# A change to a kernel

A Trainium2 kernel in raw Bass. Each change is traced through the code before it is run; then its result is given, and at the end why.

## The inputs

From the reference program:

~~~python
D_MODEL = 1024
BATCH = 1
SEQ = 256
DEPTH = 2
D_FF = 2816
DN_HEADS = 4
DN_HEAD_DIM = 128
DN_KEY_DIM = DN_HEADS * DN_HEAD_DIM
DN_VAL_DIM = DN_HEADS * DN_HEAD_DIM
DN_CONV = 4
DN_CHUNK = 64
CV_CHANNELS = 512
CV_KERNEL = 31
MLA_HEADS = 4
MLA_Q_LORA = 384
MLA_KV_LORA = 256
MLA_NOPE = 128
MLA_ROPE = 64
MLA_V = 128
ATTN_BLOCK = 128
ROPE_THETA = 10000.0
N_BRANCHES = 3
DEEPNORM_ALPHA = (2 * DEPTH) ** 0.25
DEEPNORM_BETA = (8 * DEPTH) ** -0.25
NORM_EPS = 1e-5
IN_SIZES = (DN_KEY_DIM, DN_KEY_DIM, DN_VAL_DIM, DN_VAL_DIM, DN_HEADS, DN_HEADS,
            2 * CV_CHANNELS, MLA_Q_LORA, MLA_KV_LORA, MLA_ROPE, N_BRANCHES * D_MODEL)
D_IN = sum(IN_SIZES)
N_MIXERS = 2
CONV_WIDTH = 3
ATTN_GROUPS = ((128, 1), (512, 4), (2048, 16))
N_GROUPS = len(ATTN_GROUPS)
HEADS_PER_GROUP = 5
HEAD_DIM = 64
ATTN_WIDTH = N_GROUPS * HEADS_PER_GROUP * HEAD_DIM
N_EXPERTS = 8
TOP_K = 2
D_FF_EXPERT = 2816
RMS_EPS = 1e-6
N_EVEN = (DEPTH + 1) // 2
N_ODD = DEPTH // 2
def setup_inputs(seed=0):
    out = dict(first_inputs(seed))
    for name, value in second_inputs(seed + 1).items():
        if name != "x":
            out[name + "_2"] = value
    return out
def setup_inputs(seed=0):
    import zlib
    import numpy as np
    out = dict(_drawn_inputs(seed))
    spreads = {}
    factors = {'b_gate': 8.0,
     'dn_a_log': 2.888,
     'dn_norm_w': 18.223,
     'cv_glu_b': 7.794,
     'cv_dw_b': 6.033,
     'cv_ln_g': 8.0,
     'cv_ln_b': 8.0,
     'cv_b_pw2': 4.579,
     'mla_q_norm_w': 8.0,
     'mla_kv_norm_w': 8.0}
    for name, (base, spread) in spreads.items():
        noise = np.random.default_rng([zlib.crc32(name.encode()), seed]).standard_normal(out[name].shape)
        drawn = base * np.exp(spread * noise) if base else spread * noise
        out[name] = jnp.asarray(drawn.astype(out[name].dtype))
    for name, factor in factors.items():
        out[name] = (out[name] * factor).astype(out[name].dtype)
    return out
~~~

## The kernel

This version passes the check below. Parts that the changes do not touch are left out, as marked.

~~~python
from contextlib import ExitStack
import numpy as np
import concourse.bass as bass
from concourse import mybir
F32 = mybir.dt.float32
F32R = mybir.dt.float32r
I32 = mybir.dt.int32
ALU = mybir.AluOpType
ACT = mybir.ActivationFunctionType
AX = mybir.AxisListType
P = 128
SEQ, D, DEPTH = 256, 1024, 2
TT = SEQ // P
KD = D // P
FF, FSTEP = 2816, 256
NS = FF // FSTEP
FB = FSTEP // P
# ... lines 18 to 29 left out
PANEL = 512
KR_COLS, LAST_COLS = 192, 200
GATE_PANELS = 3 * D // PANEL
AH, AD, AG, AJ = 15, 64, 3, 5
AW = AH * AD
# ... lines 35 to 64 left out
SECOND_PANELS = (
# ... lines 66 to 77 left out
SECOND_COLUMNS, SECOND_ROWS = (1, 2, 3, 4, 5), (9, 10, 11, 12, 13)
# ... lines 79 to 86 left out
E_WIDTH, E_STEPS = 512, 6
# ... lines 88 to 90 left out
E_AT = (2 * DEPTH + 1) * NS
# ... lines 92 to 114 left out
def build(nc, a, out):
    with ExitStack() as ctx:
# ... lines 117 to 140 left out
        HT = sb("HT", [P, KD, SEQ])
        ffn_tmp = sb("ffn_tmp", [P, 2 * FB * SEQ])
# ... lines 143 to 167 left out
        small = sb("small", [P, 328])
# ... lines 169 to 177 left out
        banks = ctx.enter_context(nc.psum_tensor("banks", [P, 8, 512], F32))
# ... lines 179 to 183 left out
        gate_parts, up_parts, down_parts = parts(6144, 2048, KD, FSTEP), parts(10240, 2048, KD, FSTEP), parts(14336, 2048, FB, D)
        x_parts, unit_parts = parts(2048, 2048, KD, SEQ), parts(0, 512, FB, SEQ)
        last_down_parts, last_unit_parts = parts(6144, 2048, FB, D), parts(10240, 512, FB, SEQ)
        slot_x_parts, slot_unit_parts = parts(18432, 1024, KD, P), parts(20480, 512, E_WIDTH // P, P)
        def expert_shape(name):
            cols = expert_cols(int(name[1]))
# ... lines 190 to 198 left out
        def expert_parts(name):
            return [expert_high(name), expert_tile(name, True)]
# ... lines 201 to 306 left out
        gate_done, up_done, down_done = sem("gate_done"), sem("up_done"), sem("down_done")
        gate_high, up_high, down_high = sem("gate_high"), sem("up_high"), sem("down_high")
        gate_low, up_low, down_low = sem("gate_low"), sem("up_low"), sem("down_low")
        x_high, x_low = sem("x_high"), sem("x_low")
        unit_ready, unit_high = sem("unit_ready"), sem("unit_high")
        silu_done, act_ready, mod_used = sem("silu_done"), sem("act_ready"), sem("mod_used")
# ... lines 313 to 361 left out
        expert_used, expert_hi, expert_lo = gate_done, gate_high, gate_low
# ... lines 363 to 365 left out
        def expert_done(i, name, before=False):
            return i * E_LOADS + load_number(name) + 1 - (E_LOADS if before else 0)
        def expert_half(i, name, h, before=False):
            return E_BASE + expert_done(i, name, before) * 2 - 1 + h
# ... lines 370 to 380 left out
        def second_half(q):
            use, h = SECOND_SPLITS[q // 2], q % 2
            cols = SECOND_PANELS[use][1][0][4]
# ... lines 384 to 394 left out
        def _(sp):
# ... lines 396 to 399 left out
            def gate_load(gate, n, s):
                sp.wait_ge(gate_low, n + s + 1)
                sp.dma_start(gate_w[:], gate[:, :, columns(s % NS if isinstance(s, int) else s)]).then_inc(gate_in, 16)
            def up_load(up, n, s):
                sp.wait_ge(up_low, n + s + 1)
                sp.dma_start(up_w[:], up[:, :, columns(s % NS if isinstance(s, int) else s)]).then_inc(up_in, 16)
# ... lines 406 to 465 left out
            def panel_load(pieces, parity, l=None, use_name=None):
                at = 0
                for name, r0, nr, c0, cols in pieces:
                    k = -(-nr // P)
                    src = a[name][bass.ds(l, 1), r0:r0 + nr, c0:c0 + cols] if l is not None else a[name][0:1, r0:r0 + nr, c0:c0 + cols]
                    if nr % P:
                        dst = panel[parity][0:nr, at:at + cols]
                        src = src.rearrange("o p n -> p (o n)")
                    elif use_name == "rope_decay":
                        c = slice(0, KR_COLS) if cols == KR_COLS else slice(KR_COLS, LAST_COLS)
                        dst = v3(panel[parity], 0, k, LAST_COLS)[:, :, c]
                        src = src.rearrange("o (k p) n -> p (o k) n", p=P)
                    else:
                        dst = v3(panel[parity], at, k, cols)
                        src = src.rearrange("o (k p) n -> p (o k) n", p=P)
                    sp.dma_start(dst, src).then_inc(panel_in[parity], 16)
                    at += k * cols
            def split_load(pieces, use, l):
                name, r0, nr, c0, cols = pieces[0]
                src = a[name][bass.ds(l, 1), r0:r0 + nr, c0:c0 + cols].rearrange("o (k p) n -> p (o k) n", p=P)
                dst = v3(panel[use % 2], 0, KD, cols)
                for h, landed_half in enumerate((panel_in, panel_in_second)):
# ... lines 488 to 493 left out
            def second_split_load(pieces, use):
                name, r0, nr, c0, cols = pieces[0]
                src = a[name][0:1, r0:r0 + nr, c0:c0 + cols].rearrange("o (k p) n -> p (o k) n", p=P)
                dst = v3(panel[use % 2], 0, KD, cols)
                for h, landed_half in enumerate((panel_in, panel_in_second)):
                    if use in SECOND_COLUMNS and use >= 2:
                        sp.wait_ge(pair_done, DEPTH * 22 + 2 * (use - 2) + h + 1)
                    elif use in SECOND_ROWS and use - 2 in SECOND_ROWS and cols <= SECOND_PANELS[use - 2][1][0][4]:
# ... lines 502 to 506 left out
            def norm_loads(which, l):
                sp.dma_start(row_g[:], row(a[which + "_g"][bass.ds(l, 1), :])).then_inc(norm_in, 16)
                sp.dma_start(row_b[:], row(a[which + "_b"][bass.ds(l, 1), :])).then_inc(norm_in, 16)
# ... lines 510 to 535 left out
            for l in range(DEPTH):
# ... lines 537 to 543 left out
                for use, (use_name, pieces) in enumerate(MIXER_PANELS):
# ... lines 545 to 552 left out
                ffn_loads(of_layer("ffn2_w_gate", l), of_layer("ffn2_w_up", l), of_layer("ffn2_w_down", l), n + NS,
                          (mod[:, 1].rearrange("o (k p) n -> p (o k) n", p=P), l * 2 + 1), lambda: norm_loads("ln3", l))
            for use, (name, pieces) in enumerate(SECOND_PANELS):
# ... lines 556 to 563 left out
            first = [a[name][0, 0:1].rearrange("o (k p) n -> p (o k) n", p=P) for name in ("moe_w_gate_2", "moe_w_up_2")]
            c = slice(E_START[0], E_START[0] + E_WIDTH)
            second_panel_read(len(SECOND_PANELS))
            for h, landed_half in enumerate((expert_in, expert_in_second)):
                sp.dma_start(half_of(expert_tile("g0"), h), half_of(first[0], h)[:, :, c]).then_inc(landed_half[E_SLOT["g0"]], 16)
            sp.wait_ge(grow_done, 4)
            for h, landed_half in enumerate((expert_in, expert_in_second)):
                sp.dma_start(half_of(expert_tile("u0"), h), half_of(first[1], h)[:, :, c]).then_inc(landed_half[E_SLOT["u0"]], 16)
# ... lines 572 to 577 left out
            def expert_fetch(i, name, sources):
                s = int(name[1])
                source = sources["gud".index(name[0])]
                c = slice(E_START[s], E_START[s] + expert_cols(s))
                src = source[:, c.start // P:c.stop // P, :] if name[0] == "d" else source[:, :, c]
                for h, landed_half in enumerate((expert_in, expert_in_second)):
                    sp.wait_ge(expert_used, expert_half(i, E_AFTER[name], 1 if name in E_NARROW else h,
                                                        E_ORDER.index(E_AFTER[name]) >= E_ORDER.index(name)))
                    sp.dma_start(half_of(expert_tile(name), h), half_of(src, h)).then_inc(landed_half[E_SLOT[name]], 16)
            with sp.Fori(0, last_item) as i:
# ... lines 588 to 591 left out
                expert_fetch(i, "g0", following)
                expert_fetch(i, "d5", sources)
                expert_fetch(i, "u0", following)
# ... lines 595 to 604 left out
        def _(pool):
            def keep(tile, op, pattern, base, step, fill):
                pool.drain()
                nc.gpsimd.affine_select(out=tile, in_=tile, pattern=pattern, compare_op=op, fill=fill, base=base,
                                        channel_multiplier=step)
# ... lines 610 to 642 left out
            for l in range(DEPTH):
# ... lines 644 to 653 left out
                for first in (l * FFN_LAYER + NS, l * FFN_LAYER + FFN_LAYER)[:2 if l + 1 < DEPTH else 1]:
                    for i, half in enumerate((slice(0, KD // 2), slice(KD // 2, KD))):
                        pool.wait_ge(gate_high, first * 2 + i + 1)
                        last = nc.gpsimd.tensor_tensor(gate_parts[1][:, half, :], gate_w[:, half, :], gate_parts[0][:, half, :].bitcast(F32), ALU.subtract)
                    last.then_inc(gate_low, 1)
            pool.wait_ge(angle_ready, 1)
            nc.gpsimd.memset(band[:, 0, :, :], 0.0)
            keep(band[:, 0, 1, :], ALU.is_ge, [[1, P]], 0, -1, MASKED)
            for g in range(AG):
                for i in (0, 2):
# ... lines 664 to 669 stand in the diff
        def split_mm(out, w, x, start, stop):
            mm(out, w[0], x[0], start=start, stop=False)
            mm(out, w[0], x[1], start=False, stop=False)
            return mm(out, w[1], x[0], start=False, stop=stop)
        def ffn_in(bank, weights):
            for f in range(FB):
                for k in range(KD):
                    last = split_mm(banks[:, bank, f * SEQ:(f + 1) * SEQ], [w[:, k, f * P:(f + 1) * P] for w in weights],
                                    [v[:, k, :] for v in x_parts], k == 0, k == KD - 1)
            return last
        def ffn_gate(pe, n, s, ffn_in=ffn_in):
            pe.wait_ge(gate_low, n + s + 2)
            pe.wait_ge(silu_done, n + s + 1)
            ffn_in(4, gate_parts).then_inc(gate_done, 1)
# ... lines 684 to 692 left out
        def ffn_down_last(pe, n):
            for t in range(TT):
                for s, units, weights in ((NS - 2, unit_parts, down_parts), (NS - 1, last_unit_parts, last_down_parts)):
# ... lines 696 to 698 left out
                    for f in range(FB):
                        last = down_block(units, weights, f, t, False, s == NS - 1 and f == FB - 1)
                    if t == TT - 1:
                        last.then_inc(down_done, 1)
                    elif s == NS - 1:
                        last.then_inc(tile_done, 1)
        def ffn_down(pe, n, s, first=False, final=False, units=unit_parts, weights=down_parts, width=SEQ):
            pe.wait_ge(down_low, n + s + 2)
            pe.wait_ge(act_ready, n + s + 1)
            for f in range(FB):
# ... lines 709 to 717 stand in the diff
            ffn_down(pe, n, 0, first=True)
            with pe.Fori(2, NS - 1) as s:
                ffn_gate(pe, n, s)
                ffn_up(pe, n, s)
                ffn_down(pe, n, s - 1)
            ffn_gate(pe, n, NS - 1)
            ffn_up(pe, n, NS - 1)
            ffn_down_last(pe, n)
        def gather_pe(pe, i, in_halves=False):
            pe.wait_ge(pick_ready, i + 1)
            for b in range(KD):
                for t in range(TT):
                    last = mm(banks[:, 6 + b // 4, (b % 4) * P:(b % 4 + 1) * P], x_norm[:, t, b * P:(b + 1) * P], pick[:, t, :],
                              start=t == 0, stop=t == TT - 1)
# ... lines 732 to 750 stand in the diff
        def expert_turn_pe(pe, s, step):
            pe.wait_ge(unit_ready, step + 2)
            for f in range(expert_cols(s) // P):
                last = turn(banks[:, 3, f * P:(f + 1) * P], ffn_tmp[:, E_WIDTH + f * P:E_WIDTH + (f + 1) * P])
            last.then_inc(turned, 1)
        def expert_down_pe(pe, i, s, step, skipped=0):
            pe.wait_ge(act_ready, step + 1)
            w = expert_parts(f"d{s}")
# ... lines 759 to 762 left out
            if s == E_STEPS - 1:
                pe.wait_ge(expert_lo, expert_half(i, f"d{s}", 1))
# ... lines 765 to 769 left out
                last.then_inc(expert_used, 2 + skipped)
            else:
                for h in range(2):
                    pe.wait_ge(expert_lo, expert_half(i, f"d{s}", h))
# ... lines 774 to 776 left out
                    last.then_inc(expert_used, 1)
        def expert_pe(pe, i, final=False):
            at = E_AT + i * E_STEPS
            expert_gate_pe(pe, i, 1, at + 2)
# ... lines 781 to 788 left out
            for s in range(2, E_STEPS):
                expert_gate_pe(pe, i, s, at + s + 1)
                expert_turn_pe(pe, s - 1, at + s - 1)
                expert_up_pe(pe, i, s, at + s + 1)
                if s == E_STEPS - 2 and not final:
# ... lines 794 to 796 left out
            if not final:
                pe.wait_ge(x_low, (i + 1 + FFNS) * 2 + 2)
                expert_gate_pe(pe, i, 0, at + E_STEPS + 1)
            expert_down_pe(pe, i, E_STEPS - 1, at + E_STEPS - 1, 2 if final else 0)
            if not final:
# ... lines 802 to 804 left out
            if not final:
                pe.wait_ge(x_ready, SECOND_END[1] + i + 2)
            for t in range(TT):
                for c in range(2):
                    bank = banks[:, (2, 6)[t] + c, :]
                    mm(bank, weighT[:, t, :], slot_out[:, c * 512:(c + 1) * 512], start=True, stop=False)
                    last = mm(bank.rearrange("p (a b) -> p a b", a=4), weighT[:, t, :], slot_rest(c), start=False, stop=True)
                last.then_inc(scattered, 1)
        def spin(bank, n):
            for _ in range(n):
                mm(banks[:, bank, :], ident[:], level[:, 0:4, :].rearrange("p i c -> p (i c)"), start=True, stop=True)
        def mod_pe(pe, m, columns, blocks=range(24)):
            pe.wait_ge(mod_summed, m + 1)
            for i, b in enumerate(blocks):
# ... lines 819 to 839 left out
        act_fn = nc.scalar.activation
        def panel_high(act, n, s, landed_, done, tile, weights, high):
            act.wait_ge(landed_, (n + s) * 16 + 16)
            act.wait_ge(done, n + s + 1)
            for half in halves(tile):
                act_fn(weights[0][:, half, :], tile[:, half, :], ACT.Copy).then_inc(high, 1)
        def halves(tile):
            k = tile.shape[1] // 2
            return slice(0, k), slice(k, 2 * k)
        def gate_act(act, n, s):
            panel_high(act, n, s, gate_in, gate_done, gate_w, gate_parts, gate_high)
# ... lines 851 to 854 left out
        def turned_tile(t):
            bank = (6, 4)[t]
            return banks[:, bank:bank + 2, :].rearrange("p h (j c) -> p (h j) c", j=4)
        def turned_act(act, before):
            act.wait_ge(turned, before + 2)
            act_fn(x_parts[0][:, :, 0:P], turned_tile(0), ACT.Copy).then_inc(x_high, 1)
            for half, done in ((slice(0, 4), x_half), (slice(4, 8), x_high)):
                act.wait_ge(turned, before + 2 + half.stop // 4)
                act_fn(x_parts[0][:, half, P:], turned_tile(1)[:, half, :], ACT.Copy).then_inc(done, 1)
# ... lines 864 to 876 stand in the diff
                    gate_act(act, n, s + 1)
                    up_act(act, n, s + 1)
                    down_act(act, n, s)
# ... lines 880 to 888 stand in the diff
            tile, high = expert_tile(name), expert_high(name)
            at = E_ORDER.index(name) - 3
            whole = E_ORDER[at] in E_NARROW and name not in E_NARROW
            for h in which:
                half = halves(tile)[h]
                landed_half, base = ((expert_in, E_IN), (expert_in_second, [0] + [DEPTH] * 5))[h]
                act.wait_ge(landed_half[E_SLOT[name]], base[E_SLOT[name]] + (i * loads + own + extra) * 16 + 16)
                act.wait_ge(expert_used, expert_half(i, E_ORDER[at], 1 if whole else h, at < 0))
                act_fn(high[:, half, :], tile[:, half, :], ACT.Copy).then_inc(expert_hi, 1 if h else 1 + skipped)
        def expert_silu_act(act, i, s, step, width):
            act.wait_ge(expert_used, expert_half(i, f"g{s}", 1))
            act.wait_ge(unit_ready, step + 1)
            act_fn(ffn_tmp[:, 0:width], banks[:, 4, 0:width], ACT.Silu).then_inc(silu_done, 1)
        def expert_unit_act(act, s, step):
            blocks = expert_cols(s) // P
            act.wait_ge(turned, E_TURNED + step + 1 - E_AT)
            act_fn(slot_unit_parts[0][:, 0:blocks, :], banks[:, 3, 0:blocks * P].rearrange("p (f c) -> p f c", f=blocks),
                   ACT.Copy).then_inc(unit_high, 1)
        def expert_act(act, i, weigh_act, gathered_act, slots_act, last=False):
            at = E_AT + i * E_STEPS
# ... lines 909 to 919 left out
            final = E_STEPS - 1
            expert_silu_act(act, i, final, at + final, expert_cols(final))
            expert_unit_act(act, final - 1, at + final - 1)
            if not last:
                expert_high_act(act, i, "g0", which=(0,))
                act.wait_ge(expert_used, expert_half(i, f"u{final}", 1))
                x_high_act(act, slot_x_parts, P)
                expert_high_act(act, i, "g0", which=(1,))
            expert_high_act(act, i, f"d{final}", 2 if last else 0)
            expert_unit_act(act, final, at + final)
            if not last:
                expert_high_act(act, i, "u0")
                expert_silu_act(act, i, 0, at + E_STEPS, E_WIDTH)
            slots_act(i)
            if not last:
                expert_high_act(act, i + 1, "g1")
# ... lines 936 to 942 left out
        def ht_act(act, before, t):
            for half in range(2):
                act.wait_ge(turned, before + 2 * t + half + 1)
                act_fn(HT[:, 4 * half:4 * half + 4, t * P:(t + 1) * P],
                       banks[:, (6, 0)[t] + half, :].rearrange("p (b c) -> p b c", b=4), ACT.Copy).then_inc(ht_ready, 1)
        tt, ts, stt = nc.vector.tensor_tensor, nc.vector.tensor_scalar, nc.vector.scalar_tensor_tensor
# ... lines 949 to 952 left out
        def mod_vec(dve, m, j, cols):
            dve.wait_ge(mod_in, (m * MOD_UNITS + j) * 16 + 16)
            ts(mod_sum[:, cols], mod_w[:, 0, :], misc_col[:, 0:1], None, ALU.mult)
            for k in range(1, KD):
                dve.drain()
                stt(mod_sum[:, cols], mod_w[:, k, :], misc_col[:, k:k + 1], mod_sum[:, cols], ALU.mult, ALU.add)
            dve.drain().then_inc(mod_used, 1)
        def panel_low(dve, n, s, high, tile, weights, low):
            for i, half in enumerate(halves(tile)):
                dve.wait_ge(high, (n + s) * 2 + i + 1)
                last = tt(weights[1][:, half, :], tile[:, half, :], weights[0][:, half, :].bitcast(F32), ALU.subtract)
            last.then_inc(low, 1)
        def gate_vec(dve, n, s):
            panel_low(dve, n, s, gate_high, gate_w, gate_parts, gate_low)
        def up_vec(dve, n, s):
# ... lines 968 to 977 stand in the diff
            dve.wait_ge(x_half, f + 1)
            tt(x_parts[1][:, 0:4, P:], turned_tile(1)[:, 0:4, :], x_parts[0][:, 0:4, P:].bitcast(F32), ALU.subtract)
            dve.wait_ge(x_high, f * 2 + 2)
            tt(x_parts[1][:, 4:8, P:], turned_tile(1)[:, 4:8, :], x_parts[0][:, 4:8, P:].bitcast(F32), ALU.subtract).then_inc(x_low, 1)
        def unit_vec(dve, n, s, width):
            dve.wait_ge(silu_done, n + s + 2)
            dve.wait_ge(up_done, n + s + 2)
            tt(v3(ffn_tmp, FB * SEQ, width), ffn_tmp[:, 0:width], banks[:, 5, 0:width], ALU.mult).then_inc(unit_ready, 1)
        def ffn_vec(dve, n, m=None):
            def step(s, final=False):
                if not final:
                    gate_vec(dve, n, s + 1)
                if m is not None and not final:
                    mod_vec(dve, m, s + 1, bass.ds(s * MOD_COLS + MOD_COLS, MOD_COLS))
                elif m is not None:
                    mod_vec(dve, m, NS, slice(NS * MOD_COLS, 3 * D))
                    dve.drain().then_inc(mod_summed, 1)
                dve.drain()
                if final:
                    panel_low(dve, n, s, down_high, down_w, last_down_parts, down_low)
                unit_vec(dve, n, s, FB * SEQ)
                if not final:
                    up_vec(dve, n, s + 1)
                    down_vec(dve, n, s)
                units = last_unit_parts if final else unit_parts
                dve.wait_ge(unit_high, n + s + 1)
                tt(units[1], act_t, units[0].bitcast(F32), ALU.subtract).then_inc(act_ready, 1)
            up_vec(dve, n, 0)
            if m is not None:
                mod_vec(dve, m, 0, slice(0, MOD_COLS))
            gate_vec(dve, n, 1)
            unit_vec(dve, n, 0, FB * SEQ)
            up_vec(dve, n, 1)
            if m is not None:
                mod_vec(dve, m, 1, slice(MOD_COLS, 2 * MOD_COLS))
            down_vec(dve, n, 0)
            dve.wait_ge(unit_high, n + 1)
            tt(unit_parts[1], act_t, unit_parts[0].bitcast(F32), ALU.subtract).then_inc(act_ready, 1)
            with dve.Fori(1, NS - 1) as s:
                step(s)
            step(NS - 1, True)
        def expert_low_vec(dve, i, name, skipped=0, which=(0, 1)):
            tile, rest, high = expert_tile(name), expert_tile(name, True), expert_high(name)
            for h in which:
                half = halves(tile)[h]
                dve.wait_ge(expert_hi, (E_AT + expert_done(i, name)) * 2 - 1 + h)
                tt(rest[:, half, :], tile[:, half, :], high[:, half, :].bitcast(F32), ALU.subtract).then_inc(expert_lo, 1 if h else 1 + skipped)
        def expert_unit_vec(dve, i, s, step, width):
            dve.wait_ge(silu_done, step + 2)
            dve.wait_ge(expert_used, expert_half(i, f"u{s}", 1))
            tt(ffn_tmp[:, E_WIDTH:E_WIDTH + width], ffn_tmp[:, 0:width], banks[:, 5, 0:width], ALU.mult).then_inc(unit_ready, 1)
        def expert_rest_vec(dve, s, step):
            blocks = expert_cols(s) // P
            dve.wait_ge(unit_high, step + 1)
            tt(slot_unit_parts[1][:, 0:blocks, :], banks[:, 3, 0:blocks * P].rearrange("p (f c) -> p f c", f=blocks),
               slot_unit_parts[0][:, 0:blocks, :].bitcast(F32), ALU.subtract).then_inc(act_ready, 1)
        def expert_vec(dve, i, last=False):
            at = E_AT + i * E_STEPS
            expert_low_vec(dve, i, "u1")
            for s in range(1, E_STEPS - 1):
                expert_rest_vec(dve, s - 1, at + s - 1)
                if s == 1:
                    expert_low_vec(dve, i, "d0")
                expert_low_vec(dve, i, f"g{s + 1}")
                expert_unit_vec(dve, i, s, at + s, expert_cols(s))
                expert_low_vec(dve, i, f"u{s + 1}")
                expert_low_vec(dve, i, f"d{s}")
            final = E_STEPS - 1
            expert_rest_vec(dve, final - 1, at + final - 1)
            if not last:
                expert_low_vec(dve, i, "g0", which=(0,))
            expert_unit_vec(dve, i, final, at + final, expert_cols(final))
            if not last:
                x_low_vec(dve, i + FFNS + 1, slot_x_parts, P)
                expert_low_vec(dve, i, "g0", which=(1,))
            expert_low_vec(dve, i, f"d{final}", 2 if last else 0)
            expert_rest_vec(dve, final, at + final)
            if last:
                slots_vec(dve, i)
            else:
                expert_low_vec(dve, i, "u0")
                slots_vec(dve, i)
                expert_low_vec(dve, i + 1, "g1")
                expert_unit_vec(dve, i, 0, at + E_STEPS, E_WIDTH)
        def slots_vec(dve, i):
            for c in range(2):
                dve.wait_ge(slots_taken, USED_END + i * 2 + c + 1)
                last = tt(slot_rest(c), banks[:, c, :].rearrange("p (a b) -> p a b", a=4),
                          slot_out[:, c * 512:(c + 1) * 512].bitcast(F32).rearrange("p (a b) -> p a b", a=4), ALU.subtract)
            last.then_inc(slots_split, 1)
        def layer_norm(dve, m, scale, whole):
            for t in range(TT):
# ... lines 1070 to 1081 left out
                stt(H[:, t, :], H[:, t, :], moments[:, t, 0:1], row_g[:], ALU.subtract, ALU.mult)
# ... lines 1083 to 1090 left out
        def mixer_pe(pe, l):
# ... lines 1092 to 1101 left out
            def projection_half(use, first_pair, j):
                weights = half_ready(2 * SPLIT_USES.index(use) + j)
                bank = pair_bank(first_pair + j)
                for half in range(2):
                    for k in range(KD):
                        last = split_mm(bank[:, half * SEQ:(half + 1) * SEQ], [w[:, k, half * P:(half + 1) * P] for w in weights],
                                        [v[:, k, :] for v in x_parts], k == 0, k == KD - 1)
# ... lines 1109 to 1112 left out
            def turn_tile(t, bank):
                pe.wait_ge(norm_done, l * 6 + 2 + t + 1)
                for half in range(2):
                    for j in range(4):
                        b = 4 * half + j
                        last = turn(banks[:, bank + half, j * P:(j + 1) * P], H[:, t, b * P:(b + 1) * P])
                    last.then_inc(turned, 1)
            def project_tile(tile, j, t):
                for half in range(2):
                    c = (2 * j + half) * P
                    for k in range(KD):
                        last = mm(banks[:, 4 + j, half * SEQ + t * P:half * SEQ + (t + 1) * P], tile[:, k, c:c + P],
                                  HT[:, k, t * P:(t + 1) * P], start=k == 0, stop=k == KD - 1)
# ... lines 1126 to 1145 left out
            def row_halves(use, bank):
                for h in range(2):
                    weights = half_ready(2 * SPLIT_USES.index(use) + h)
                    for t in range(TT):
                        for j in range(4):
                            k = 4 * h + j
                            last = split_mm(banks[:, bank + t, :], [v[:, k, t * P:(t + 1) * P] for v in x_parts],
# ... lines 1153 to 1158 left out
            for t in range(TT):
                for k in range(KD):
                    last = mm(small_bank[:, LAST_COLS * t:LAST_COLS * (t + 1)], HT[:, k, t * P:(t + 1) * P], tile[:, k, :],
# ... lines 1162 to 1168 left out
            for which in range(2):
                for t in range(TT):
                    for h in range(HEADS):
                        last = turn(banks[:, 2 * which + t, h * HD:(h + 1) * HD], conv[:, 4 * which + h, t * P:(t + 1) * P])
# ... lines 1173 to 1266 left out
            def out_pair(bank, tile, src, kb, j):
                out_half(bank, tile, src, kb, j, 0)
                out_half(bank, tile, src, kb, j, 1).then_inc(y_done, 1)
# ... lines 1270 to 1302 left out
            for b in range(QB + KVB):
                bank = (0, 0, 1, 2, 2)[b]
# ... lines 1305 to 1401 left out
        def mixer_act(act, l):
# ... lines 1403 to 1406 left out
            def high(q):
# ... lines 1408 to 1427 left out
            copy(x_parts[0], HT[:]).then_inc(half_high, 1)
# ... lines 1429 to 1547 left out
            for b in range(QB + KVB):
                bank, at = (0, 0, 1, 2, 2)[b], (0, SEQ, 0, 0, SEQ)[b]
# ... lines 1550 to 1583 left out
        def mixer_vec(dve, l):
# ... lines 1585 to 1588 left out
            def low(first, last):
                for q in range(first, last):
                    raw_, rest, high = mix_half(q)
                    dve.wait_ge(half_high, l * MIX_SPLITS + q + 2)
                    tt(rest, raw_, high.bitcast(F32), ALU.subtract).then_inc(half_low, 1)
            dve.wait_ge(half_high, l * MIX_SPLITS + 1)
            tt(x_parts[1], HT[:], x_parts[0].bitcast(F32), ALU.subtract).then_inc(mix_low, 1)
# ... lines 1596 to 1724 left out
            tt(inv8, one(ident[:]).to_broadcast([P, TT * HEADS, P]), inv8, ALU.subtract).then_inc(inv_start, 1)
# ... lines 1726 to 1740 left out
            for i in range(5):
                for t in range(TT):
# ... lines 1743 to 1747 left out
                    tt(f, f, banks[:, t, :], ALU.subtract).then_inc(step_done, 1)
# ... lines 1749 to 1781 left out
            for c in range(4):
                t, r = c // 2, slice((c % 2) * CHUNK, (c % 2 + 1) * CHUNK)
                if c:
                    dve.wait_ge(read_done, l * 3 + c)
                    tt(v_new[r, t, :, :].rearrange("p h c -> p (h c)"), u_tok[r, t, :, :].rearrange("p h c -> p (h c)"),
                       banks[r, 0, :], ALU.subtract).then_inc(v_new_ready, 1)
# ... lines 1788 to 1823 left out
            for t in range(TT):
                q = banks[:, 3, t * SEQ:(t + 1) * SEQ].rearrange("p (h c) -> p h c", h=HEADS)
                k = lora[:, t, QL + KVL:704].rearrange("p (o c) -> p o c", o=1)
                for heads, src, dsts in ((HEADS, q, (q_rot[:, t, :, :],)), (1, k, (k_rot[:, t, 0:1, :], k_rot[:, t, 1:2, :]))):
# ... lines 1828 to 1837 left out
                    for dst in dsts:
                        tt(dst[:, :, 0:HALF], part_[0], part_[1], ALU.subtract)
# ... lines 1840 to 1867 left out
        FFNS = 2 * DEPTH + 1
        PAIRS, TAKEN = DEPTH * 22, DEPTH * 23
        @block.tensor
        def _(pe):
            for s in (gate_done, up_done, down_done):
# ... lines 1873 to 1879 left out
            for l in range(DEPTH):
# ... lines 1881 to 1887 left out
                ffn_pe(pe, n + NS, l * 2 + 1)
# ... lines 1889 to 1915 left out
            for j in range(2):
                for half in range(2):
                    c = (2 * j + half) * P
                    for k in range(KD):
                        last = mm(banks[:, 4 + j, half * SEQ:(half + 1) * SEQ], tile[:, k, c:c + P], HT[:, k, :],
# ... lines 1921 to 1946 left out
            ffn_pe(pe, FFN2, FFNS - 1)
            norm_pe(2)
            tile = v3(panel_ready(8), 0, KD, PANEL)
            for t in range(TT):
                for k in range(KD):
                    last = mm(banks[:, 4 + t, 0:PANEL], HT[:, k, t * P:(t + 1) * P], tile[:, k, :], start=k == 0, stop=k == KD - 1)
                last.then_inc(pair_done, 1)
            pe.wait_ge(mix_low, DEPTH + 2)
            for use in SECOND_ROWS:
                i = 2 * (use - 8)
                cols = SECOND_PANELS[use][1][0][4]
                if i >= 4:
                    pe.wait_ge(pair_taken, TAKEN + 8 + i - 2)
                for h in range(2):
                    weights = second_half_ready(2 * SECOND_SPLITS.index(use) + h)
                    for t in range(TT):
                        for j in range(4):
                            k = 4 * h + j
                            last = split_mm(banks[:, 4 + (i + t) % 4, 0:cols], [v[:, k, t * P:(t + 1) * P] for v in second_x_parts],
# ... lines 1966 to 1981 left out
            for h in range(AH):
# ... lines 1983 to 1987 left out
                r, b = slice((h % 2) * AD, (h % 2 + 1) * AD), h // 2
# ... lines 1989 to 2028 left out
            for t in range(TT):
                for k in range(KD):
                    last = mm(banks[:, 6, t * NE:(t + 1) * NE], HT[:, k, t * P:(t + 1) * P], router[:, k, :], start=k == 0, stop=k == KD - 1)
# ... lines 2032 to 2034 left out
            for t in range(TT):
                mm(banks[:, 7, t * NE:(t + 1) * NE], prefix[:], chosen[:, t, :], start=True, stop=t == 0)
                if t:
                    mm(banks[:, 7, t * NE:(t + 1) * NE], ones[:], chosen[:, 0, :], start=False, stop=True)
            for t in range(TT):
                mm(banks[:, 7, 16:16 + NE], ones[:], chosen[:, t, :], start=t == 0, stop=t == TT - 1)
            mm(banks[:, 6, 0:P], ones[:], prefix[:], start=True, stop=True).then_inc(counted, 1)
            spin(5, 10)
# ... lines 2043 to 2049 stand in the diff
            expert_pe(pe, last_item, True)
        @block.scalar
        def _(act):
            act.drain().then_inc(silu_done, 1)
            act.wait_ge(setup_turned, 1)
            act_fn(mod_bias[:], banks[:, 3, 0:P], ACT.Copy)
            act_fn(misc_col[:, 0:8], banks[:, 3, P:P + 8], ACT.Silu)
            act_fn(misc_col[:, 8:32], banks[:, 3, P + 8:P + 32], ACT.Copy)
            act_fn(small[:, 320:324], banks[:, 3, 160:164], ACT.Copy).then_inc(col_ready, 1)
            for l in range(DEPTH):
# ... lines 2060 to 2073 left out
                gate_act(act, n + NS, 0)
                std_act(act, l * LN_LAYER + 2, LN_EPS, [1])
                turned_act(act, l * 12 + 8)
                ffn_act(act, n + NS)
                std_act(act, l * LN_LAYER + 3, 4 * LN_EPS, [0])
                if l + 1 < DEPTH:
                    act.wait_ge(down_done, n + 2 * NS + 1)
# ... lines 2081 to 2096 left out
            def norm_act(j):
                for q in (0, 2):
                    act.wait_ge(turned, 4 * (NORMS + j) + q + 1)
                    for half in range(2):
                        b = 2 * q + half
                        last = act_fn(HT[:, b, :], banks[:, 4 + q, half * SEQ:(half + 1) * SEQ], ACT.Identity,
# ... lines 2103 to 2105 left out
            def norm_high_act(j):
                for q in range(4):
# ... lines 2108 to 2110 left out
                    for half in range(2):
                        b = 2 * q + half
                        last = act_fn(x_parts[0][:, b, :], banks[:, 4 + q, half * SEQ:(half + 1) * SEQ], ACT.Identity,
                                      scale=mod_scale[:, b:b + 1], bias=mod_col[:, 24 * j + b:24 * j + b + 1])
                    if q % 2:
                        last.then_inc(x_high, 1)
# ... lines 2117 to 2120 left out
            def second_high(q):
# ... lines 2122 to 2126 left out
                first = 2 * len(SECOND_COLUMNS)
                if q >= first + 3:
                    rows_free(act, SECOND_SPLITS[(q - 3) // 2], (q - 3) % 2)
                elif 3 <= q < first:
# ... lines 2131 to 2133 left out
            def second_x_high(j):
                act.wait_ge(ht_ready, 4 * (DEPTH + 1 + j))
                act_fn(second_x_parts[0], HT[:], ACT.Copy).then_inc(half_high, 1)
# ... lines 2137 to 2156 left out
            for i in range(12):
# ... lines 2158 to 2167 left out
                cols = min(PANEL, 2 * AW - PANEL * use) if i < 8 else AW // 2
                dst = a_qk[:, t, use * PANEL:use * PANEL + cols] if i < 8 else a_v[:, t, (use - 4) * cols:(use - 3) * cols]
                act_fn(dst, banks[:, 4 + i % 4, 0:cols], ACT.Copy).then_inc(pair_taken, 1)
            def blocks_act(dst, bank, q):
                if q < 3:
                    return act_fn(dst[:, 2 * q:2 * q + 2, :], banks[:, bank, :].rearrange("p (a b) -> p a b", a=2), ACT.Copy)
                act_fn(dst[:, 6, :], banks[:, bank, 0:SEQ], ACT.Copy)
                return act_fn(dst[0:AW % P, 7, :], banks[0:AW % P, bank, SEQ:], ACT.Copy)
# ... lines 2176 to 2193 left out
            def gathered_blocks(blocks):
                for b in blocks:
                    last = act_fn(HT[:, b, 0:P], banks[:, 6 + b // 4, (b % 4) * P:(b % 4 + 1) * P], ACT.Identity,
# ... lines 2197 to 2202 left out
            def slots_act(i):
                act.wait_ge(down_done, i + FFNS * NS + 2)
                act_fn(slot_out[:, 0:512], banks[:, 0, :], ACT.Copy).then_inc(slots_taken, 1)
                act.wait_ge(expert_used, expert_half(i, "d5", 1))
# ... lines 2207 to 2210 left out
            expert_high_act(act, -1, "g0")
            expert_high_act(act, -1, "u0", 2)
            act.wait_ge(plan_ready, 1)
            last_item = act.value_load(plan[0:1, ITEMS:ITEMS + 1], min_val=3, max_val=ITEMS - 2)
            for h, half in enumerate(halves(HT)):
# ... lines 2216 to 2220 left out
                act_fn(slot_x_parts[0][:, half, :], HT[:, half, 0:P], ACT.Copy).then_inc(x_high, 1)
            expert_high_act(act, 0, "g1")
            expert_silu_act(act, -1, 0, E_AT, E_WIDTH)
            with act.Fori(0, last_item) as i:
# ... lines 2225 to 2228 left out
        def _(dve):
            for s in (gate_low, up_low, down_low, unit_ready, mod_used):
# ... lines 2231 to 2245 left out
            for l in range(DEPTH):
# ... lines 2247 to 2253 left out
                layer_norm(dve, l * LN_LAYER + 1, 2 * ALPHA, (down_done, n + NS + 1))
# ... lines 2255 to 2257 left out
                ffn_vec(dve, n + NS, l * 2 + 1)
# ... lines 2259 to 2287 left out
            def second_low(first, last):
                for q in range(first, last):
                    raw_, rest, high = second_half(q)
                    dve.wait_ge(half_high, DEPTH * MIX_SPLITS + q + (2 if q < 2 * len(SECOND_COLUMNS) else 3))
                    tt(rest, raw_, high.bitcast(F32), ALU.subtract).then_inc(half_low, 1)
            def second_x_low(j):
                dve.wait_ge(half_high, DEPTH * MIX_SPLITS + (1 if j == 0 else 2 + 2 * len(SECOND_COLUMNS)))
                tt(second_x_parts[1], HT[:], second_x_parts[0].bitcast(F32), ALU.subtract).then_inc(mix_low, 1)
            second_x_low(0)
            second_low(0, 3)
            for g in (1, 2):
# ... lines 2299 to 2302 left out
                ts(hot, hot, 1.0, -MASKED, ALU.subtract, ALU.mult)
# ... lines 2304 to 2310 left out
            for i in range(4):
                two = slice(2 * i, 2 * i + 2)
# ... lines 2313 to 2325 left out
            for i in range(4):
                two = slice(2 * i, 2 * i + 2)
# ... lines 2328 to 2338 left out
            dve.wait_ge(x_high, (FFNS - 1) * 2 + 1)
            norm_vec(1, (0, 1))
            dve.drain()
            x_low_vec(dve, FFNS - 1)
# ... lines 2343 to 2347 left out
            dve.wait_ge(down_done, FFN2 + NS + 1)
# ... lines 2349 to 2354 left out
            for t in range(TT):
# ... lines 2356 to 2369 left out
                tt(dst[:, :, 0:HALF], p0, p1, ALU.subtract)
                tt(dst[:, :, HALF:], p2, p3, ALU.add).then_inc(a_rotated, 1)
            dve.wait_ge(setup_done, 1)
            def blocks_vec(dst, bank, q):
                if q < 3:
                    return nc.vector.tensor_copy(dst[:, 2 * q:2 * q + 2, :], banks[:, bank, :].rearrange("p (a b) -> p a b", a=2))
                nc.vector.tensor_copy(dst[:, 6, :], banks[:, bank, 0:SEQ])
                return nc.vector.tensor_copy(dst[0:AW % P, 7, :], banks[0:AW % P, bank, SEQ:])
# ... lines 2378 to 2389 left out
            for t in range(TT):
                own = a_neg[:, t * AH:(t + 1) * AH]
                low = a_low[:, t * AJ:(t + 1) * AJ]
                nc.vector.tensor_reduce(low, own.rearrange("p (g j) -> p j g", g=AG), AX.X, ALU.min)
                dve.drain()
                tt(a_up[:, t * AH:(t + 1) * AH].rearrange("p (g j) -> p g j", g=AG), low.rearrange("p (o j) -> p o j", o=1).to_broadcast([P, AG, AJ]),
                   own.rearrange("p (g j) -> p g j", g=AG), ALU.subtract)
# ... lines 2397 to 2412 left out
            for t in range(TT):
                for i, heads in enumerate((8, AH - 8)):
                    c = slice(8 * i * AD, (8 * i + heads) * AD)
# ... lines 2416 to 2451 left out
            tt(r_exp, r_second, r_first, ALU.subtract).then_inc(route_exp, 1)
# ... lines 2453 to 2465 left out
            for step, src, dst in ((1, passes, more), (2, more, end_item), (4, end_item, more)):
                dve.drain()
                nc.vector.tensor_copy(dst[:, 0:step], src[:, 0:step])
                tt(dst[:, step:], src[:, step:], src[:, 0:NE - step], ALU.add)
# ... lines 2470 to 2472 left out
            tt(first_item, end_item, passes, ALU.subtract)
# ... lines 2474 to 2477 left out
            def pick_expert(out_, src):
                tt(item_tmp, item_hot, by_expert(src), ALU.mult)
                dve.drain()
                nc.vector.tensor_reduce(out_, item_tmp, AX.X, ALU.add)
# ... lines 2482 to 2494 left out
            tt(item_pass, count_up[:, 0:ITEMS], item_pass, ALU.subtract)
# ... lines 2496 to 2501 left out
                for t in range(TT):
                    last = ts(weigh[:, t, :], count_up, mod_sum[:, bass.ds(256 + t * ITEMS + i, 1)], None, ALU.is_equal)
                last.then_inc(weigh_ready, 1)
            def pick_vec(i):
                for t in range(TT):
                    last = ts(pick[:, t, :], count_up, mod_sum[:, bass.ds(256 + t * ITEMS + i, 1)], None, ALU.is_equal)
                last.then_inc(pick_ready, 1)
            dve.drain().then_inc(sum_done, 2)
# ... lines 2510 to 2515 stand in the diff
            nc.vector.reciprocal(r_w1, r_w1)
            dve.drain()
            tt(r_exp, r_exp, r_w1, ALU.mult)
            tt(r_hot1, r_hot1, wide(r_w1, TT, NE), ALU.mult)
            dve.drain()
# ... lines 2521 to 2536 stand in the diff
                    b = (2, 6)[t]
                    stt(experts_sum[:, t, :], banks[:, b:b + 2, :].rearrange("p b c -> p (b c)"), mod_sum[:, bass.ds(288 + t * ITEMS + i, 1)],
                        experts_sum[:, t, :], ALU.mult, ALU.add).then_inc(sum_done, 1)
            with dve.Fori(0, last_item) as i:
                expert_vec(dve, i)
                sum_vec(i)
                weigh_vec(i + 1)
                pick_vec(i + 2)
# ... lines 2545 to 2578 left out
~~~

## The check

Each version is built for the chip and then run in the instruction-level simulator with its race detector on. The run must end, and the outputs must be finite and agree with the reference within bounds. A version can fail by a data race, a semaphore race, a deadlock, NaN or inf, wrong values, a read of memory that it has not written, or a refusal by the build. The simulator fills memory that was never written with NaN and refuses most reads of bytes that still belong to an earlier tile. The race detector takes semaphore waits and drains, with what follows from them, as order. Queue order serves between TensorE's matmuls and transposes, except in the row-tile case below; on another engine it does not order a compute instruction's write after an earlier compute instruction's read, whatever the distance. It also counts as data races, when nothing orders them, two engines on one PSUM bank and 32-partition quadrant, reads included; two matmuls from different row tiles of one tiling mode into one bank and quadrant; and two Pool instructions in which different Q7 cores both read or both write the same 16 partitions, the cores being counted from each operand's start partition. A wait on an engine's compute instruction covers its earlier compute instructions. Most reads of SBUF or PSUM bytes last written under another tensor's name are refused, padding included.

## Change 1, to the kernel above

~~~diff
--- before.py
+++ after.py
@@ -664,6 +664,7 @@
                     keep(band[:, g, i, :], ALU.is_ge, [[-1, P]], 0, 1, MASKED)
             pool.drain().then_inc(setup_done, 1)
         mm = nc.tensor.matmul
+        FIRST_BANK = 1
         def turn(out, tile):
             k = tile.shape[0]
             return nc.tensor.transpose(out, tile, ident[0:k, 0:k])
@@ -709,9 +710,23 @@
                 for t in range(width // P):
                     last = down_block(units, weights, f, t, first and f == 0, final and f == FB - 1)
             last.then_inc(down_done, 1)
+        def ffn_gate_first(pe, n, x_done):
+            pe.wait_ge(gate_low, n + 2)
+            pe.wait_ge(silu_done, n + 1)
+            pe.wait_ge(x_high, x_done)
+            high, low = gate_parts
+            for f in range(FB):
+                out_, cols = banks[:, FIRST_BANK, f * SEQ:(f + 1) * SEQ], slice(f * P, (f + 1) * P)
+                for k in range(KD):
+                    mm(out_, high[:, k, cols], x_parts[0][:, k, :], start=k == 0, stop=False)
+                    mm(out_, low[:, k, cols], x_parts[0][:, k, :], start=False, stop=False)
+                if f == 0:
+                    pe.wait_ge(x_low, x_done)
+                for k in range(KD):
+                    last = mm(out_, high[:, k, cols], x_parts[1][:, k, :], start=False, stop=k == KD - 1)
+            last.then_inc(gate_done, 1)
         def ffn_pe(pe, n, f):
-            pe.wait_ge(x_low, f * 2 + 2)
-            ffn_gate(pe, n, 0)
+            ffn_gate_first(pe, n, f * 2 + 2)
             ffn_up(pe, n, 0)
             ffn_gate(pe, n, 1)
             ffn_up(pe, n, 1)
@@ -732,19 +747,30 @@
                 if in_halves and b == KD // 2 - 1:
                     last.then_inc(gathered, 1)
             last.then_inc(gathered, 1)
-        def expert_in_pe(pe, i, name, bank, skipped=0, first=False):
+        def expert_gate_first(pe):
+            high, low = expert_parts("g0")
+            for h in range(2):
+                pe.wait_ge(expert_lo, expert_half(-1, "g0", h))
+                pe.wait_ge(x_high, FFNS * 2 + h + 1)
+                for k in range(KD // 2 * h, KD // 2 * (h + 1)):
+                    mm(banks[:, 4, :], slot_x_parts[0][:, k, :], high[:, k, :], start=k == 0, stop=False)
+                    mm(banks[:, 4, :], slot_x_parts[0][:, k, :], low[:, k, :], start=False, stop=False)
+            for h in range(2):
+                pe.wait_ge(x_low, FFNS * 2 + h + 1)
+                for k in range(KD // 2 * h, KD // 2 * (h + 1)):
+                    last = mm(banks[:, 4, :], slot_x_parts[1][:, k, :], high[:, k, :], start=False, stop=k == KD - 1)
+                last.then_inc(expert_used, 1)
+        def expert_in_pe(pe, i, name, bank, skipped=0):
             w = expert_parts(name)
             cols = expert_cols(int(name[1]))
             for h in range(2):
                 pe.wait_ge(expert_lo, expert_half(i, name, h))
-                if first:
-                    pe.wait_ge(x_low, FFNS * 2 + h + 1)
                 for k in range(KD // 2 * h, KD // 2 * (h + 1)):
                     last = split_mm(banks[:, bank, 0:cols], [v[:, k, :] for v in slot_x_parts], [v[:, k, :] for v in w], k == 0, k == KD - 1)
                 last.then_inc(expert_used, 1 if h else 1 + skipped)
-        def expert_gate_pe(pe, i, s, step, first=False):
+        def expert_gate_pe(pe, i, s, step):
             pe.wait_ge(silu_done, step)
-            expert_in_pe(pe, i, f"g{s}", 4, first=first)
+            expert_in_pe(pe, i, f"g{s}", 4)
         def expert_up_pe(pe, i, s, step, skipped=0):
             pe.wait_ge(unit_ready, step)
             expert_in_pe(pe, i, f"u{s}", 5, skipped)
@@ -864,13 +890,13 @@
         def x_high_act(act, x=x_parts, width=SEQ):
             for half in halves(HT):
                 act_fn(x[0][:, half, :], HT[:, half, 0:width], ACT.Copy).then_inc(x_high, 1)
-        def silu_act(act, n, s, width):
+        def silu_act(act, n, s, width, bank=4):
             act.wait_ge(gate_done, n + s + 2)
             act.wait_ge(unit_ready, n + s + 1)
-            act_fn(ffn_tmp[:, 0:width], banks[:, 4, 0:width], ACT.Silu).then_inc(silu_done, 1)
+            act_fn(ffn_tmp[:, 0:width], banks[:, bank, 0:width], ACT.Silu).then_inc(silu_done, 1)
         def ffn_act(act, n):
-            def step(s, final=False):
-                silu_act(act, n, s, FB * SEQ)
+            def step(s, first=False, final=False):
+                silu_act(act, n, s, FB * SEQ, FIRST_BANK if first else 4)
                 if final:
                     panel_high(act, n, s, down_in, gate_done, down_w, last_down_parts, down_high)
                 else:
@@ -880,9 +906,10 @@
                 act.wait_ge(unit_ready, n + s + 2)
                 act_fn((last_unit_parts if final else unit_parts)[0], act_t, ACT.Copy).then_inc(unit_high, 1)
             up_act(act, n, 0)
-            with act.Fori(0, NS - 1) as s:
+            step(0, first=True)
+            with act.Fori(1, NS - 1) as s:
                 step(s)
-            step(NS - 1, True)
+            step(NS - 1, final=True)
         def expert_high_act(act, i, name, skipped=0, which=(0, 1)):
             loads, own = slot_loads(name)
             extra = 1 if E_SLOT[name] in (E_SLOT["g0"], E_SLOT["u0"]) else 0
@@ -968,10 +995,13 @@
             panel_low(dve, n, s, up_high, up_w, up_parts, up_low)
         def down_vec(dve, n, s):
             panel_low(dve, n, s, down_high, down_w, down_parts, down_low)
+        def x_low_half(dve, f, i, x=x_parts, width=SEQ):
+            half = halves(HT)[i]
+            dve.wait_ge(x_high, f * 2 + i + 1)
+            tt(x[1][:, half, :], HT[:, half, 0:width], x[0][:, half, :].bitcast(F32), ALU.subtract).then_inc(x_low, 1)
         def x_low_vec(dve, f, x=x_parts, width=SEQ):
-            for i, half in enumerate(halves(HT)):
-                dve.wait_ge(x_high, f * 2 + i + 1)
-                tt(x[1][:, half, :], HT[:, half, 0:width], x[0][:, half, :].bitcast(F32), ALU.subtract).then_inc(x_low, 1)
+            for i in range(2):
+                x_low_half(dve, f, i, x, width)
         def turned_vec(dve, f):
             dve.wait_ge(x_high, f * 2 + 1)
             tt(x_parts[1][:, :, 0:P], turned_tile(0), x_parts[0][:, :, 0:P].bitcast(F32), ALU.subtract).then_inc(x_low, 1)
@@ -2043,7 +2073,8 @@
             pe.wait_ge(plan_ready, 1)
             last_item = pe.value_load(plan[0:1, ITEMS:ITEMS + 1], min_val=3, max_val=ITEMS - 2)
             gather_pe(pe, 0, True)
-            expert_gate_pe(pe, -1, 0, E_AT + 1, True)
+            pe.wait_ge(silu_done, E_AT + 1)
+            expert_gate_first(pe)
             expert_up_pe(pe, -1, 0, E_AT + 1, 2)
             with pe.Fori(0, last_item) as i:
                 expert_pe(pe, i)
@@ -2510,6 +2541,7 @@
             last_item = dve.value_load(plan[0:1, ITEMS:ITEMS + 1], min_val=3, max_val=ITEMS - 2)
             pick_vec(0)
             expert_low_vec(dve, -1, "g0")
+            x_low_half(dve, FFNS, 0, slot_x_parts, P)
             dve.wait_ge(route_exp, 2)
             ts(r_w1, r_exp, 1.0, None, ALU.add)
             dve.drain()
@@ -2521,16 +2553,16 @@
             tt(r_hot2, r_hot2, wide(r_exp, TT, NE), ALU.mult)
             dve.drain()
             tt(v3(small, 256, TT, NE), r_hot1, r_hot2, ALU.add)
-            dve.drain()
+            x_low_half(dve, FFNS, 1, slot_x_parts, P)
+            expert_low_vec(dve, -1, "u0", 2)
+            expert_low_vec(dve, 0, "g1", which=(0,))
             for t in range(TT):
                 pick_expert(item_gate[:, t, :], route[:, t * NE:(t + 1) * NE])
-            dve.drain()
-            x_low_vec(dve, FFNS, slot_x_parts, P)
-            expert_low_vec(dve, -1, "u0", 2)
+                if t == 0:
+                    expert_low_vec(dve, 0, "g1", which=(1,))
+                    expert_unit_vec(dve, -1, 0, E_AT, E_WIDTH)
             weigh_vec(0)
             pick_vec(1)
-            expert_low_vec(dve, 0, "g1")
-            expert_unit_vec(dve, -1, 0, E_AT, E_WIDTH)
             def sum_vec(i):
                 for t in range(TT):
                     dve.wait_ge(scattered, i * 2 + t + 1)
~~~

### Trace

1. The hunks in order.
- `FIRST_BANK = 1`: a name for a PSUM bank.
- `ffn_gate_first`: gate 0 of each FFN goes into bank 1. It waits on `gate_low`, `silu_done` and `x_high`, and on `x_low` only before the `x_parts[1]` products. It increments `gate_done`.
- `ffn_pe`: the leading `x_low` wait is gone and the new function is called.
- `expert_gate_first`: g0 of item -1 goes into bank 4. The high-x products come first, then the low-x products. `expert_used` rises by 1 per half.
- `expert_in_pe` and `expert_gate_pe`: the `first` argument is dropped.
- `silu_act` takes a bank; `ffn_act` peels step 0 out of the Fori.
- `x_low_half` is split out of `x_low_vec`.
- PE start: an explicit wait `silu_done, E_AT + 1`, then the new function.
- DVE start: x-low half 0 moves ahead of the `route_exp` wait. Half 1, u0 and g1 half 0 replace a drain. g1 half 1 and the unit product move inside the `pick_expert` loop, and the drain after the loop goes.

2. Arithmetic of `ffn_gate_first`. For each f, k runs 0..7 with high·xh and low·xh, then k 0..7 with high·xl. That is 24 products, the same set as `split_mm`. Start is set only on the first and stop only on the last. The start for f=1 clears bits over the whole of bank 1, as the Trainium skill's PSUM page describes, but f=0 is finished by then and its data stay.

3. Does an accumulation or a read in bank 1 overlap? `turned_tile` uses banks 6,7 and 4,5, so ACT and DVE reads of x avoid bank 1. The x values descend from H after both tiles, and `x_high >= 2f+2` needs the second turned tile. `ffn_down(pe, n, 0, first=True)` waits `act_ready >= n+1`, which descends through the unit product from the silu read of bank 1. `ffn_up` on bank 5 and gate 1 on bank 4 come after `x_low >= 2f+2`, so the DVE reads of banks 4,5 are over. Some mod or mixer readers of bank 1 may be in left-out lines.

4. ACT trips: step 0 reads bank 1, the Fori covers 1..9, step 10 is final. That makes 11 = NS. Step 0 waits `gate_done >= n+2`, raised by the new function. `gate_act(n,1)` waits the same value. Counts agree.

5. `expert_gate_first`. Loop one takes h=0 (k 0..3), then h=1 (k 4..7), with `expert_lo` and `x_high` waits. Loop two waits `x_low >= 2·FFNS+1`, issues k 0..3 and increments; then waits `x_low >= 2·FFNS+2`, issues k 4..7 and increments. Start occurs at k=0 of loop one and stop at k=7 of loop two. The increments are 1 and 1, as with `skipped=0`. The half-0 increment follows every read of half 0, so reuse of that tile half is safe.

6. Can the DVE start deadlock? Half 0 of x-low waits on `x_high`, which ACT raises after the gather; PE gathers after `pick_ready >= 1`, already given by `pick_vec(0)`. No printed DVE increment stood between that place and the old one, so ACT cannot be waiting for one. g1 high waits on g0's use, and both x-low halves precede it. The unit product needs the u0 matmul, which needs `expert_lo` for u0, given just before. `pick_ready` 2 is needed only later. No cycle appears.

7. Writes of `slot_x_parts[1]` now come earlier. Earlier DVE accesses are covered by `pick_ready` → PE gather → ACT → `x_high` → DVE. That chain holds without the removed drain. The semaphore order on `expert_lo` is still g0, u0, g1, so no threshold changes meaning.

8. What did the removed drain guard? Before: `tt(v3(small, 256, TT, NE), r_hot1, r_hot2, ALU.add)`, then `dve.drain()`, then `pick_expert(item_gate[:, t, :], route[:, t * NE:(t + 1) * NE])`. The sum of the two weighted one-hots is the per-token, per-expert gate; the read side takes TT blocks of NE columns to form `item_gate`. The definition of `route` is left out, but this is the only printed producer of those gate values, so `route` is taken to be these 16 columns. The read is then a DVE read of a DVE write.

9. Does a wait in the replacement cover that write?
- `x_low_half(..., 1, ...)` waits `x_high >= 2·FFNS+2`, raised by ACT after the gather. It does not descend from the `small` write.
- u0 waits on `expert_hi`; ACT made that copy before `plan_ready`.
- g1 half 0 waits on ACT's copy of g1 half 0. Going by the DVE order (g1, u1, d0, ..., g0, d5, u0), index 0 minus 3 gives g0 of item -1. g0 is 512 wide, so `whole` should be false and the threshold is g0's half 0. PE raises that after `x_low >= 2·FFNS+1`.

That value comes from `x_low_half(..., 0, ...)`, issued before `route_exp` and so before the `small` write. Only g0's half 1 depends on the later x-low half, whose completion would cover the write. The wait for g1 half 1 sits after the first `pick_expert`.

10. So on trip t=0, `tt(item_tmp, item_hot, by_expert(src), ALU.mult)` reads columns written with no drain and no completion wait in between, only four other DVE instructions. The Trainium skill's VectorE page says the engine's own DRAIN does not make a same-engine read after write safe. It measured that one intervening op removes the stale read on silicon, so values may well come out right. The detector, however, takes waits and drains as order. On trip t=1 the g1 half 1 wait does cover the write.

11. Remaining places. `item_gate` is read in `sum_vec` after `scattered`, which descends from later DVE increments, so the second removed drain is replaced. ACT's silu can now write `ffn_tmp[:, 0:512]` while `pick_expert` runs; whether `item_tmp` lies there is in left-out lines. `expert_unit_vec` waits for both its inputs.

12. The FFN change and the bank 1 move close through `act_ready` and `x_low`. The expert matmul split closes by its counts. What stays open is the first `pick_expert` reading the gate columns after the drain was replaced by work whose waits reach only back to x-low half 0. The forecast is a data race reported on those SBUF bytes; the doubt is in the hidden alias and in how the detector treats a DVE read four instructions after the write.

Verdict before the run: it fails with a data race (chance of passing: 33 in 100).

### Result

The version failed with a data race.

~~~text
RaceCondition: Single-core race (core 0)
READ(small) without proper synchronization with prior op WRITE(small) which is DVE instruction #1980, but this READ is only synchronized with DVE instructions through #1979.
Prior Instruction I-14956 : DVE TensorTensor out=[dt.float32@small_set+256:[[328, 128], [1, 16]]] in=[dt.float32@small_set+176:[[328, 128], [1, 16]], dt.float32@small_set+192:[[328, 128], [1, 16]]] op=AluOpType.add 
Current Instruction I-14965 : DVE TensorTensor out=[dt.float32@mod_sum_set+128:[[3072, 128], [1, 128]]] in=[dt.float32@mod_sum_set:[[3072, 128], [1, 128]], dt.float32@small_set+256:[[328, 128], [0, 16], [1, 8]]] op=AluOpType.mult 
~~~

## Trying a fix

Steps 8 to 10 found this fault. DVE #1980 (I-14956) writes `small` 256 to 271; the first `pick_expert`, I-14965, multiplies from 256 on, covered only through #1979. A drain just before the loop supplies the missing completion and leaves the early x-low and expert work in place.

~~~diff
--- before.py
+++ after.py
@@ -2557,4 +2557,5 @@
             expert_low_vec(dve, -1, "u0", 2)
             expert_low_vec(dve, 0, "g1", which=(0,))
+            dve.drain()
             for t in range(TT):
                 pick_expert(item_gate[:, t, :], route[:, t * NE:(t + 1) * NE])
~~~

The drain completes the gate sum before either `pick_expert` reads it. It changes no semaphore count and waits on nothing from another engine, so it adds no deadlock. `item_gate` is read only after `scattered`, which follows a later DVE increment. The remaining risk is a later fault that this race hid: the moved g1 half 1 and unit product, or left-out aliases of `item_tmp` and `weigh`. Chance of passing: 84 in 100.

The patched version passed the check.

The run confirms that one drain before the loop closes the race and that no later fault was hidden in the check; the patched version was not run on a chip. The patch cures the fault and keeps the early work ahead of the drain. A drain straight after the add would also serve. No hunk was tested alone.

## Why change 1 failed

The rule that decides is the check's: waits and drains give order, and queue position on the Vector engine does not. The Trainium skill's VectorE page agrees that DVE's built-in flush does not make a same-engine read after write safe. Before the change, the drain straight after the add protected the read.

The same page measured on trn2 that one intervening DVE op removes the stale read. With four here, a chip would probably read correctly, so probably only the checker objects. This kernel was not run on a chip.

The trace in hindsight. Steps 8 to 10 decided it.

Step 12 says "a DVE read four instructions after the write". Four DVE instructions lie between, so the read is the fifth after.

Step 8 took `route` to be the `small` columns although its definition is left out; the message confirms it with `small_set+256`. Step 9's load order is a guess, since `E_ORDER` is not printed. Step 11's doubt about `item_tmp` is settled: it is at `mod_sum_set+128`, outside `ffn_tmp`. Step 3 left hidden bank 1 readers open. The patched version keeps the move to bank 1 and passes, so the check finds no fault there. The same holds for the drain after the loop, which step 11 discusses and the patched version leaves out.

To carry over. When work with semaphore waits replaces a `dve.drain()`, take each access that relied on the drain and look ahead of it for another drain, or for one wait that descends from a DVE increment on the earlier access itself or on a later DVE compute instruction. If every such wait descends only from earlier increments and no drain is left, the checker sees the two accesses as unordered.
